# A change to a kernel

A Trainium2 kernel in raw Bass. Each change is traced through the code before it is run; then its result is given, and at the end why.

## The inputs

From the reference program:

~~~python
D_MODEL = 1024
BATCH = 1
SEQ = 256
DEPTH = 2
HEAD_DIM = 64
RWKV_DIM = 3 * D_MODEL // 8
CONV_DIM = D_MODEL // 4
ATTN_DIM = D_MODEL - RWKV_DIM - CONV_DIM
RWKV_HEADS = RWKV_DIM // HEAD_DIM
CONV_GROUPS = CONV_DIM // HEAD_DIM
ATTN_HEADS = ATTN_DIM // HEAD_DIM
DECAY_LORA = 32
ICLR_LORA = 32
VRES_LORA = 16
GATE_LORA = 64
RWKV_IN = 3 * RWKV_DIM + DECAY_LORA + ICLR_LORA + GATE_LORA
CONV_IN = 3 * CONV_DIM
ATTN_IN = 3 * ATTN_DIM
N_IN = RWKV_IN + CONV_IN + ATTN_IN
CONV_WIDTH = 3
DILATED_PATTERNS = ((128, 1), (512, 4), (2048, 16))
ATTN_BLOCK = 128
DIL_SPAN = ATTN_BLOCK * 16
ROPE_THETA = 10000.0
D_FF = 3584
N_EXPERTS = 8
TOP_K = 2
MOE_BLOCK = 128
N_DENSE = (DEPTH + 1) // 2
N_MOE = DEPTH // 2
NORM_EPS = 1e-6
GN_EPS = 64e-5
kernel_name = 'hybrid_rwkv7_shortconv_dilatedattn_moe'
~~~

The reference program's inputs, by name, type and shape:

~~~text
x: float32 [1, 256, 1024]
mix_norm: float32 [2, 1024]
w_in: float32 [2, 1024, 3200]
tshift_mu: float32 [2, 1280]
vres_w_in: float32 [1, 1024, 16]
vres_mu: float32 [1, 16]
vres_v0: float32 [1, 384]
vres_v2: float32 [1, 16, 384]
decay_w0: float32 [2, 384]
decay_w2: float32 [2, 32, 384]
iclr_a0: float32 [2, 384]
iclr_a2: float32 [2, 32, 384]
gate_g2: float32 [2, 64, 384]
k_k: float32 [2, 384]
k_a: float32 [2, 384]
r_k: float32 [2, 6, 64]
ln_x_w: float32 [2, 384]
ln_x_b: float32 [2, 384]
conv_w: float32 [2, 3, 256]
conv_out_norm: float32 [2, 4, 64]
q_norm: float32 [2, 64]
k_norm: float32 [2, 64]
attn_out_norm: float32 [2, 6, 64]
w_o: float32 [2, 1024, 1024]
ffn_norm: float32 [2, 1024]
dense_wg: float32 [1, 1024, 3584]
dense_wu: float32 [1, 1024, 3584]
dense_wd: float32 [1, 3584, 1024]
router: float32 [1, 1024, 8]
moe_wg: float32 [1, 8, 1024, 3584]
moe_wu: float32 [1, 8, 1024, 3584]
moe_wd: float32 [1, 8, 3584, 1024]
~~~

## The kernel

This version passes the check below. Parts that the changes do not touch are left out, as marked.

~~~python
from contextlib import ExitStack
import numpy as np
import concourse.bass as bass
from concourse import mybir
F32 = mybir.dt.float32
F32R = mybir.dt.float32r
I32 = mybir.dt.int32
U32 = mybir.dt.uint32
U8 = mybir.dt.uint8
ALU = mybir.AluOpType
ACT = mybir.ActivationFunctionType
AX = mybir.AxisListType
P = 128
D = 1024
T = 256
L = 2
KT = D // P
RW = 384
NRT = RW // P
HEADS = 6
# ... lines 21 to 23 left out
NE = 8
C = 64
NC = T // C
CW = 512
NJ = F // CW
HALF = KT * CW // 2
SLOTS = 6
FIRST_OVER = 4
# ... lines 32 to 43 left out
N_CONST = _at
# ... lines 45 to 51 left out
N_PARAM = _at
def constant_tables():
# ... lines 54 to 80 left out
    bias = np.where(seen > 0, np.log(np.maximum(seen, 1)), -1e30)
# ... lines 82 to 93 left out
    masks = np.zeros((P, 2, 6, C), np.float32)
    for lev in range(6):
        b = 1 << lev
        near = in_chunk // (2 * b) == col // (2 * b)
        masks[:, 0, lev] = near & (in_chunk // b % 2 == 1) & (col // b % 2 == 0)
        masks[:, 1, lev] = near & (in_chunk // b % 2 == 0) & (col // b % 2 == 1)
    return c, masks.reshape(P, -1)
def decoder_trunk(nc, x, consts, masks, params, lora, vres_v2, w_in, vres_w, w_o, dense_wg, dense_wu, dense_wd,
                  router, gains, moe_wg, moe_wu, moe_wd, h_rows, out):
    with ExitStack() as ctx:
        def sem(name):
            return ctx.enter_context(nc.semaphore(name))
        ring = ctx.enter_context(nc.sbuf_tensor("ring", [P, SLOTS, HALF], F32))
        ARENA = 26100
        arena = ctx.enter_context(nc.sbuf_tensor("arena", [P, ARENA], F32))
        mask8 = ctx.enter_context(nc.sbuf_tensor("mask8", [P, 12 * C], U8))
# ... lines 110 to 121 left out
        psum = ctx.enter_context(nc.psum_tensor("bank", [P, 8, 512], F32))
        bank = [psum[:, b, :] for b in range(8)]
# ... lines 124 to 135 left out
        cst = keep.take(N_CONST)
        prm = keep.take(L * N_PARAM)
        lora_w = keep.take(L * RW).rearrange("p (l n) -> p l n", l=L)
        v2w = keep.take(RW)
        vres_wt = keep.take(KT * 16).rearrange("p (k n) -> p k n", k=KT)
        router_w = keep.take(KT * NE).rearrange("p (k n) -> p k n", k=KT)
        xT = keep.take(KT * T).rearrange("p (k t) -> p k t", k=KT)
        hT = keep.take(KT * T).rearrange("p (k t) -> p k t", k=KT)
# ... lines 144 to 149 stand in the diff
        v_att = keep.take(2 * RW).rearrange("p (b n) -> p b n", b=2)
        v_first = keep.take(NRT * T).rearrange("p (i t) -> p i t", i=NRT)
# ... lines 152 to 171 left out
        over = Region(ring[:, FIRST_OVER:SLOTS, :].rearrange("p s n -> p (s n)"), (SLOTS - FIRST_OVER) * HALF)
# ... lines 173 to 185 left out
        tok_k = hT.rearrange("p k t -> p (k t)")[:, 0:2 * RW]
# ... lines 187 to 189 left out
        x_slots = moe.take(D)
        yg = moe.take(D)
# ... lines 192 to 198 left out
        x_tok = moe.take(2 * D).rearrange("p (b d) -> p b d", b=2)
        h_tok = moe.take(2 * D).rearrange("p (b d) -> p b d", b=2)
        gain_rows = spare[:, 0:D]
# ... lines 202 to 205 left out
        mask_in = sq_qk.rearrange("p k t -> p (k t)")[:, 0:12 * C]
# ... lines 207 to 210 left out
        def const(name, rows=P):
            at, n = CONST_COLS[name]
            return cst[0:rows, at:at + n]
        def param(l, name, i=0):
            at = l * N_PARAM + PARAM_COLS[name][0] + i
            return prm[:, at:at + 1]
# ... lines 217 to 239 left out
        ident = const("ident")
        ones = const("ones")
        selin = const("selin").rearrange("p (t m) -> p t m", t=6)
# ... lines 243 to 249 stand in the diff
        ring_in = [sem(f"ring_in{s}") for s in range(SLOTS)]
        hi_ready = sem("hi_ready")
        lo_ready = sem("lo_ready")
# ... lines 253 to 258 stand in the diff
        rt_ready = sem("rt_ready")
        eps_set = sem("eps_set")
# ... lines 261 to 267 left out
        mask_set = sem("mask_set")
        rn_ready = sem("rn_ready")
        h_ready = sem("h_ready")
# ... lines 271 to 345 left out
        x_ffn = sem("x_ffn")
# ... lines 347 to 428 left out
        for l in range(L):
# ... lines 430 to 437 left out
                stream += [("o", l, ch, hf, (wo_done, 4 * l + 2 * (ch + 1))) for hf in range(2)]
            if l == 0:
# ... lines 440 to 446 stand in the diff
            filled[at_slot] += 1
            slot_of.append(at_slot)
            count_of.append(16 * filled[at_slot])
            before.append(user[at_slot])
            user[at_slot] = n
            at_slot = (at_slot + 1) % SLOTS
# ... lines 453 to 455 left out
        FILLS = PER_E // SLOTS
        assert PER_E % SLOTS == 0
        e_slot = [(at_slot + i) % SLOTS for i in range(PER_E)]
        PIECES_E = 2 * PER_E
        e_count = [16 * (filled[e_slot[i]] + i // SLOTS + 1) for i in range(PER_E)]
        e_before = [user[e_slot[i]] for i in range(SLOTS)]
# ... lines 462 to 465 left out
            return ring[:, slot, :].rearrange("p (i c) -> p i c", i=2)
        SUM_BANKS = (7, 5, 3, 5)
# ... lines 468 to 483 stand in the diff
                    return sp.dma_start(half_rows(slot), w[r0:r0 + 2 * P, :].rearrange("(i p) n -> p i n", p=P))
                lo, hi = CW * j, min(CW * (j + 1), w.shape[1])
                rows = w[hf * 4 * P:(hf + 1) * 4 * P, lo:hi]
                return sp.dma_start(half_cols(slot)[:, :, 0:hi - lo], rows.rearrange("(k p) n -> p k n", p=P))
            def mixers_done(l):
                sp.wait_ge(y_out, l + 1)
                sp.wait_ge(att_out, NRT * (l + 1))
            for n, (kind, l, j, hf, _) in enumerate(stream):
                slot = slot_of[n]
                if before[n] is not None:
                    sp.wait_ge(*stream[before[n]][4])
                    if stream[before[n]][0] == "in" and kind != "in" and slot >= FIRST_OVER:
# ... lines 496 to 501 stand in the diff
                fetch(kind, e_slot[i], w[e], j, hf).then_inc(ring_in[e_slot[i]], 16)
            AHEAD = EXPERT.index(("d", 0, 0)) + 1
            def moe_pass(p):
                base = MOE0 // 2 + p * NE * PER_E
                for i in range(SLOTS):
                    if p:
                        sp.wait_ge(lo_ready, 2 * (base + i - SLOTS + 1))
                    else:
                        sp.wait_ge(*stream[e_before[i]][4])
                        if e_slot[i] >= FIRST_OVER:
                            mixers_done(L - 1)
                    load_expert(0, i)
                for i in range(SLOTS, AHEAD):
                    sp.wait_ge(lo_ready, 2 * (base + i - SLOTS + 1))
                    load_expert(0, i)
                with sp.Fori(0, NE - 1) as e:
                    done = e * PIECES_E + 2 * base
                    for i in range(AHEAD, PER_E + AHEAD):
                        sp.wait_ge(lo_ready, done + 2 * (i - SLOTS + 1))
                        load_expert(e + i // PER_E, i % PER_E)
                for i in range(AHEAD, PER_E):
                    sp.wait_ge(lo_ready, 2 * (base + (NE - 1) * PER_E + i - SLOTS + 1))
                    load_expert(NE - 1, i)
            moe_pass(0)
            sp.wait_ge(flag_ready, 1)
            over_full = sp.value_load(flag[0:1, 0:1])
            with sp.If(over_full > 0):
                moe_pass(1)
        @block.gpsimd
        def _(pool):
# ... lines 532 to 536 left out
            def convolution(l):
# ... lines 538 to 540 left out
                for i in range(2):
                    last = pool.tensor_scalar(cy[:, i, :], cu[:, i, :], param(l, "conv_w", 4 + i), None, ALU.mult)
                then(last)
                for back in (1, 2):
                    for i in range(2):
                        then(pool.tensor_scalar(conv_tmp[:, back:T], cu[:, i, 0:T - back],
                                                param(l, "conv_w", 2 * (2 - back) + i), None, ALU.mult))
                        then(pool.tensor_tensor(cy[:, i, back:T], cy[:, i, back:T], conv_tmp[:, back:T], ALU.add))
# ... lines 549 to 555 stand in the diff
                pool.tensor_copy(by_six(invT), spread(eye, 2 * HEADS)).then_inc(inv_init, 1)
                for n, mask in ((1, "strict"), (2, "incl")):
# ... lines 558 to 590 left out
                moe_pass(1)
        @block.tensor
# ... lines 593 to 615 stand in the diff
                if k == KT - 1:
                    last.then_inc(ss_ready, 1)
            def spread_rms(n):
                pe.wait_ge(ms_ready, n + 1)
                for b in range(2):
                    last = mm(bank[SUM_BANKS[n]][:, T + b * P:T + (b + 1) * P], rms[:, b:b + 1].to_broadcast([P, P]), ident)
                last.then_inc(rn_ready, 1)
            def norm(n):
                for k in range(KT):
                    sum_squares(n, k)
                spread_rms(n)
# ... lines 627 to 639 left out
            def project(l, place, kind, n, first, final, u):
# ... lines 641 to 651 left out
                for k in range(KT):
# ... lines 653 to 657 left out
                    elif kind == "cm":
                        c0 = n % 4 * P
                        last = mm(b[:, 0:T], w[:, c0:c0 + P], hT[:, k, :], k == 0, k == KT - 1)
                    elif kind == "vres":
                        last = mm(b[0:16, 0:T], vres_wt[:, k, :], hT[:, k, :], k == 0, k == KT - 1)
                    else:
                        last = mm(b[:, 0:P], hT[:, k, n * P:(n + 1) * P], w[:, 0:P], k == 0, k == KT - 1)
# ... lines 665 to 926 left out
            def turn_probs(l, h):
# ... lines 928 to 931 left out
                for b in range(3):
                    last = pe.transpose(bank[3][:, b * P:(b + 1) * P], probs[a % 2][:, b * P:(b + 1) * P], ident)
# ... lines 934 to 941 left out
            def turn_rows(i):
                pe.wait_ge(wo_added, 4 * (L - 1) + i + 1)
                for k in (2 * i, 2 * i + 1):
                    for b in range(2):
                        last = pe.transpose(bank[ROWS_BANKS[k // 4][b]][:, k % 4 * P:(k % 4 + 1) * P],
                                            xT[:, k, b * P:(b + 1) * P], ident)
# ... lines 948 to 950 left out
                for k in ((), range(4), (4, 5), (6, 7))[i]:
                    for b in range(2):
                        last = pe.matmul(bank[1][:, b * NE:(b + 1) * NE], xT[:, k, b * P:(b + 1) * P], router_w[:, k, :],
# ... lines 954 to 956 left out
            def turn_output(l):
                pe.wait_ge(on_ready, l + 1)
                pe.wait_ge(o_ready, HEADS * l + HEADS)
                for i in range(NRT):
                    for b in range(2):
                        at = i % 2 * T + b * P
                        last = pe.transpose(bank[(4, 3)[i // 2]][:, at:at + P],
                                            o_tok[:, b, 2 * i:2 * i + 2, :].rearrange("p h d -> p (h d)"), ident)
# ... lines 965 to 972 stand in the diff
                    for i in range(6):
                        last = mm(bank[5 + i // 2][:, i % 2 * T:i % 2 * T + T], const("rot"), pT[:, 16 + i, :])
                    last.then_inc(rot_done, 1)
                def lora_wa():
                    pe.wait_ge(rope_ready, l + 1)
                    pe.wait_ge(lora_act, l + 1)
                    pe.wait_ge(inputs_in, 16 * N_INPUTS)
# ... lines 980 to 989 left out
                for u, unit in enumerate(us):
                    ch = CHUNKS[unit[0]]
                    at = unit[1:3]
                    if ch in TOGETHER:
                        if unit[3]:
                            project_together(l, ch, [v[1:3] for v in us if v[0] == unit[0]], u, HOOKS.get(ch, {}))
# ... lines 996 to 1001 stand in the diff
                        pe.wait_ge(lora_kept, LORA0[l] + LORAS[l])
                        pe.wait_ge(hs_sq, l + 1)
# ... lines 1004 to 1026 left out
                if l == 0:
                    spread_rms(1)
# ... lines 1029 to 1070 left out
            def moe_pass(p):
# ... lines 1072 to 1096 left out
                def column_chunk(kind, j, at1):
# ... lines 1098 to 1100 left out
                    for q in range(4):
                        pe.wait_ge(lo_ready, at1 * PIECES_E + (MOE0 + 4 * place_of[(kind, j)] + q + 1))
                        for i in range(2):
                            k = 2 * q + i
                            ks, cs = slice(k * P, (k + 1) * P), slice(i * CW, (i + 1) * CW)
# ... lines 1106 to 1108 left out
                def turn(j, at1):
# ... lines 1110 to 1112 left out
                    for i in range(4):
                        last_ = pe.transpose(bank[6][:, i * P:(i + 1) * P], act_b[j % 2][:, i * P:(i + 1) * P],
                                             ident)
                    last_.then_inc(at_done, 1)
                def down(j, at1):
                    pe.wait_ge(at_low, at1 * NJ + (j + 1))
                    for q in range(4):
                        pe.wait_ge(lo_ready, at1 * PIECES_E + (MOE0 + 4 * place_of[("d", j)] + q + 1))
                        for hf in range(2):
                            ks, cs = slice(q * P, (q + 1) * P), slice(hf * CW, (hf + 1) * CW)
                            last_ = three(bank[4 + hf][:, :], at_hi[:, j % 2, ks], at_lo[:, j % 2, ks],
# ... lines 1124 to 1160 left out
        def _(act):
            steps = [0]
            def then(ins):
                steps[0] += 1
                ins.then_inc(act_step, 1)
# ... lines 1166 to 1181 stand in the diff
                for q in pieces:
                    n = halves[("in", l, ch, q // 2)]
                    if q % 2 == 0:
                        act.wait_ge(ring_in[slot_of[n]], count_of[n])
                    act.wait_ge(pc_free, IN0[l, ch] + q + 1)
                    copy(w_hi[:, q, :], ring[:, slot_of[n], q % 2 * PIECE:(q % 2 + 1) * PIECE]).then_inc(hi_ready, 1)
            def keep_rows(hf):
                act.wait_ge(pe_turned, hf + 1)
                for b in range(2):
                    copy(x_tok[:, b, 512 * hf:512 * (hf + 1)], bank[ROWS_BANKS[hf][b]][:, :]).then_inc(act_turned, 1)
            def norm(n, ready, between=None, then_keep=None):
                done, base, tiles = ready
                if n == 2:
                    between(range(0, 3))
                for i in range(KT // tiles):
                    act.wait_ge(done, base + i + 1)
                    ks = slice(tiles * i, tiles * (i + 1))
# ... lines 1199 to 1215 stand in the diff
            def keep_unit(l, kind, n):
                u = [v[1:3] for v in units(l)].index((kind, n))
                act.wait_ge(unit_done, SINGLE0[l] + [v[1:3] for v in singles(l)].index((kind, n)) + 1)
                b = bank[bank_place(l, u)[0]]
                if kind == "cm":
                    ins = copy(pT[:, n, :], b[:, 0:T])
                elif kind == "vres":
                    ins = copy(pv[0:16, :], b[0:16, 0:T])
                else:
                    ins = copy(v_att[:, n, 2 * P:3 * P], b[:, 0:P])
                ins.then_inc(unit_kept, 1)
            def keep_pair(l, ch, kind, n):
# ... lines 1228 to 1230 left out
                copy(pT[:, n:n + 2, :] if kind == "cm" else v_att[:, 0:2, 0:2 * P], b).then_inc(unit_kept, 2)
            def keep_lora(l, n, o, banks, func, bias):
                act.wait_ge(lora_done, LORA0[l] + n + 1)
                for i in range(NRT):
                    src = bank[banks[i // 2]][:, i % 2 * T:i % 2 * T + T]
                    if bias:
                        last = act.activation(o[:, i, :], src, func, bias=param(l, bias, i))
                    else:
                        last = copy(o[:, i, :], src)
                last.then_inc(lora_kept, 1)
            def recurrence(l):
                def keep_tok(n, o, b):
                    act.wait_ge(tok_done, 8 * l + n + 1)
                    copy(o, bank[b][:, 0:RW]).then_inc(tok_kept, 1)
                def keep_raw(n, b0):
                    act.wait_ge(gram_done, 6 * l + (4, 6)[n])
                    for e in range(2):
                        last = copy(half(gram[1 + n], e), bank[b0 + e][:, 0:QUAD])
# ... lines 1249 to 1254 left out
                for lev in range(1, 6):
                    if lev >= 2:
                        keep_probs(l, lev - 2)
                    for e in range(2):
                        act.wait_ge(lt_done, 10 * l + 2 * (lev - 1) + e + 1)
                        copy(half(lt, e), bank[e][:, 0:QUAD]).then_inc(lt_kept, 1)
# ... lines 1261 to 1270 left out
                for u in range(2):
                    act.wait_ge(lv_done, 2 * l + u + 1)
                    copy(lv[:, u * RW:(u + 1) * RW], bank[u][:, 0:RW]).then_inc(lv_kept, 1)
# ... lines 1274 to 1277 left out
                copy(p1[C:P, 0:RW], bank[4][C:P, 0:RW]).then_inc(p1_kept, 1)
                act.wait_ge(p1_done, 2 * l + 2)
                copy(p1[:, RW:2 * RW], bank[5][:, 0:RW]).then_inc(p1_kept, 1)
# ... lines 1281 to 1292 left out
                act.activation(conv_rms, conv_rms, ACT.Sqrt).then_inc(conv_root, 1)
# ... lines 1294 to 1296 left out
                act.activation(small[:, 96:108], small[:, 96:108], ACT.Sqrt, bias=eps, scale=1.0 / HD).then_inc(on_root, 1)
                keep_cross(3)
                act.wait_ge(bonus_ready, l + 1)
                for i in range(NRT):
                    last = act.activation(bonus[:, i, :], bonus[:, i, :], ACT.Identity, bias=param(l, "ln_b", i))
                last.then_inc(bonus_biased, 1)
                act.wait_ge(ot_done, l + 1)
                for i in range(NRT):
                    act.activation(pT[:, 16 + i, :], bank[(4, 3)[i // 2]][:, i % 2 * T:i % 2 * T + T], ACT.Identity,
                                   scale=param(l, "out_g", i)).then_inc(att_out, 1)
                act.wait_ge(gn_var, l + 1)
                act.activation(small[:, 64:76], small[:, 64:76], ACT.Sqrt, bias=gn_eps, scale=1.0 / HD).then_inc(gn_root, 1)
            def output_squares(l, h):
                act.wait_ge(o_ready, HEADS * l + h + 1)
                for b in range(2):
                    last = act.activation(o_sq[:, b, h, :], o_tok[:, b, h, :], ACT.Square,
                                          accum_out=small[:, 96 + b * HEADS + h:97 + b * HEADS + h])
                last.then_inc(o_squared, 1)
            def exponentials(l, h):
                a = HEADS * l + h
                act.wait_ge(mx_ready, a + 1)
                for b, cols in enumerate((slice(0, P), slice(P, 3 * P))):
                    pr = probs[a % 2][:, cols]
                    at_ = 2 * (a % 2) + b
                    last = act.activation(pr, pr, ACT.Exp, bias=small[:, 80 + at_:81 + at_],
                                          accum_out=small[:, 84 + at_:85 + at_])
                last.then_inc(ex_done, 1)
            def keep_probs(l, h):
                act.wait_ge(tp_done, HEADS * l + h + 1)
                copy(probs_t, bank[3][:, 0:3 * P]).then_inc(tp_kept, 1)
            def dense_split(kind, j, pieces=range(4)):
                for q in pieces:
# ... lines 1329 to 1332 left out
                    copy(w_hi[:, q, :], ring[:, slot_of[n], q % 2 * PIECE:(q % 2 + 1) * PIECE]).then_inc(
                        hi_ready, 1)
            def split(kind, j, at1, pieces=range(4)):
                for q in pieces:
# ... lines 1337 to 1339 left out
                        act.wait_ge(ring_in[e_slot[h]], at1 * (16 * FILLS) + e_count[h])
                    act.wait_ge(pc_free, at1 * PIECES_E + (MOE0 + c + 1))
# ... lines 1342 to 1349 stand in the diff
                split_in(l, 5, range(3, 4))
                split_in(l, 2, range(0, 3))
                keep_pair(l, 5, "cm", 20)
                act.wait_ge(unit_kept, kept(l, "cm", 21))
                act.wait_ge(mask_set, 1)
                act.activation(sq_qk, pT[:, 16:22, :], ACT.Square).then_inc(qk_sq, 1)
                keep_pair(l, 5, "va", 0)
                split_in(l, 2, range(3, 4))
# ... lines 1358 to 1362 left out
                split_in(l, 0, range(0, 3))
                keep_pair(l, 2, "cm", 8)
                keep_pair(l, 2, "cm", 10)
                act.wait_ge(lora_ready, l + 1)
                act.activation(lora_in[0:32, :], lora_in[0:32, :], ACT.Tanh)
# ... lines 1368 to 1374 stand in the diff
                keep_pair(l, 0, "cm", 0)
                keep_pair(l, 0, "cm", 2)
# ... lines 1377 to 1379 left out
                for kind, n in [("cm", n) for n in (4, 5, 6, 7, 12, 13, 14, 15)]:
                    keep_unit(l, kind, n)
                    if (kind, n) == ("cm", 5):
                        act.wait_ge(cs_ready, l + 1)
                        then(act.activation(inv_w.rearrange("p i (c t) -> p i c t", c=NC), w65[:, :, :, 1:C + 1],
                                            ACT.Exp, scale=DECAY))
                        act.activation(w65, w65, ACT.Exp, scale=-DECAY).then_inc(w_ready, 1)
# ... lines 1387 to 1392 left out
                norm(2 * l + 1, (wo_added, 4 * l, 2), lambda pieces: split("g", 0, 0, pieces) if l else dense_split("g", 0, pieces),
                     (lambda: keep_rows(0)) if l else None)
                if l == 0:
                    high_h(1)
                if l == 0:
# ... lines 1398 to 1404 left out
                    def dense_high(j):
# ... lines 1406 to 1409 left out
                        copy(da_parts(j)[0], dense_act).then_inc(da_high, 1)
# ... lines 1411 to 1423 left out
            def write_rows():
# ... lines 1425 to 1427 left out
                act.dma_start(out.rearrange("(b p) d -> p b d", p=P), x_tok).then_inc(out_set, 16)
            def moe_pass(p):
                def gathered(at1):
                    for f in range(2):
                        act.wait_ge(ga_done, at1 * 2 + (f + 1))
                        copy(xg_hi[:, f * CW:(f + 1) * CW], bank[1 + 2 * f][:, :]).then_inc(ga_kept, 1)
# ... lines 1434 to 1438 left out
                def turned(j, at1):
                    act.wait_ge(at_done, at1 * NJ + (j + 1))
                    copy(at_hi[:, j % 2, :], bank[6][:, :]).then_inc(at_kept, 1)
                def expert(e, at1, last_one):
# ... lines 1443 to 1457 left out
                    for hf in range(2):
                        act.activation(yg[:, hf * 512:(hf + 1) * 512], bank[4 + hf][:, :], ACT.Identity,
                                       scale=gate_e).then_inc(yg_kept, 1)
# ... lines 1461 to 1480 left out
        def _(dve):
# ... lines 1482 to 1487 left out
            TS = dve.tensor_scalar
            STT = dve.scalar_tensor_tensor
            def split_in(l, ch, pieces=range(4)):
                for q in pieces:
                    n = halves[("in", l, ch, q // 2)]
                    dve.wait_ge(hi_ready, IN0[l, ch] + q + 1)
                    TT(w_lo[:, q, :], ring[:, slot_of[n], q % 2 * PIECE:(q % 2 + 1) * PIECE],
                       w_hi[:, q, :].bitcast(F32), ALU.subtract).then_inc(lo_ready, 1)
            def h_low_part(n, k):
                dve.wait_ge(h_high, KT * n + k + 1)
# ... lines 1498 to 1505 stand in the diff
                dve.reciprocal(rms, rms).then_inc(ms_ready, 1)
                dve.wait_ge(rn_ready, n + 1)
                for k in range(KT):
# ... lines 1509 to 1523 stand in the diff
                then(TS(t_[0:rows, :, 0:1], p_[0:rows, :, 0:1], -1.0, None, ALU.mult))
                then(TT(t_[0:rows, :, 1:T], p_[0:rows, :, 0:T - 1], p_[0:rows, :, 1:T], ALU.subtract))
                for i in range(n):
                    o = p_[0:rows, i, :] if o_ is None else o_
                    ins = STT(o, t_[0:rows, i, :], mu(i)[0:rows, :], p_[0:rows, i, :], ALU.mult, ALU.add)
                return ins
            def head_factor(n, b, first, second, ops):
                dve.wait_ge(hs_sum, n + 1)
                then(TS(head_rn[0:SEL_ROWS, :], bank[b][0:SEL_ROWS, 0:T], first, second, *ops))
                dve.reciprocal(head_rn[0:SEL_ROWS, :], head_rn[0:SEL_ROWS, :]).then_inc(hs_rec, 1)
            def recurrence(l):
# ... lines 1535 to 1566 left out
                for q in range(2):
                    TS(ta_t.rearrange("p i (u q t) -> p u i q t", u=2, q=2)[:, :, :, q, :],
# ... lines 1569 to 1600 left out
                dve.reciprocal(conv_rms, conv_rms).then_inc(conv_ready, 1)
# ... lines 1602 to 1617 left out
                then(TS(mean, mean, 1.0 / HD, None, ALU.mult))
# ... lines 1619 to 1623 left out
                then(dve.reciprocal(var, var))
# ... lines 1625 to 1627 left out
                for i in range(NRT):
                    last = STT(pT[:, i, :], bank[4 + i // 2][:, i % 2 * T:(i % 2 + 1) * T], param(l, "ln_w", i),
# ... lines 1630 to 1633 left out
            def largest_score(l, h):
                a = HEADS * l + h
                pr = probs[a % 2]
                nmax = small[:, 80 + 2 * (a % 2):82 + 2 * (a % 2)]
# ... lines 1638 to 1640 left out
                if h == HEADS - 1:
                    TS(conv_rms, bank[2][:, 3 * P:3 * P + 8], 1.0 / HD, NORM_EPS, ALU.mult, ALU.add).then_inc(conv_kept, 1)
                STT(pr, bank[2][:, 0:3 * P], HD ** -0.5, const("bias"), ALU.mult, ALU.add).then_inc(sc_read, 1)
# ... lines 1644 to 1646 left out
                TS(nmax, nmax, -1.0, None, ALU.mult).then_inc(mx_ready, 1)
            def keep_output(l, h):
# ... lines 1649 to 1651 left out
                then(dve.reciprocal(small[:, 88 + at_:90 + at_], small[:, 84 + at_:86 + at_]))
                dve.wait_ge(pv_done, a + 1)
                for b in range(2):
                    last = TS(o_tok[:, b, h, :], bank[3][:, 384 + b * HD:384 + (b + 1) * HD],
                              small[:, 88 + at_ + b:89 + at_ + b], None, ALU.mult)
                last.then_inc(o_ready, 1)
                dve.wait_ge(o_ready, a + 1)
            out_ss = small[:, 96:108]
            o12 = o_tok.rearrange("p b h d -> p (b h) d")
            def dense_split(kind, j, pieces=range(4)):
                for q in pieces:
# ... lines 1663 to 1666 left out
            def split(kind, j, at1, pieces=range(4)):
                for q in pieces:
                    c = 4 * place_of[(kind, j)] + q
                    dve.wait_ge(hi_ready, at1 * PIECES_E + (MOE0 + c + 1))
                    raw = ring[:, e_slot[c // 2], c % 2 * PIECE:(c % 2 + 1) * PIECE]
# ... lines 1672 to 1686 stand in the diff
                split_in(l, 0, range(0, 1))
                dve.wait_ge(hs_bc, 2 * l + 1)
                for i in range(6):
                    last = STT(pT[:, 16 + i, :], pT[:, 16 + i, :], param(l, "q_g" if i < 3 else "k_g"),
                               bank[5 + i // 2][:, i % 2 * T:i % 2 * T + T], ALU.mult, ALU.mult)
                last.then_inc(hs_used, 1)
                split_in(l, 0, range(1, 3))
                dve.wait_ge(unit_kept, kept(l, "cm", 9))
                shift(l, pT[:, 9:10, :], lambda i: param(l, "mu", 9), tmp1, lora_in).then_inc(lora_ready, 1)
                dve.wait_ge(lora_ready, l + 1)
                if l:
                    dve.wait_ge(unit_kept, kept(l, "vres", 0))
                    pv3 = pv.rearrange("p (a t) -> p a t", a=1)
                    shift(l, pv3, lambda i: param(l, "vres_mu"), tmp1, None, 16).then_inc(vres_shifted, 1)
# ... lines 1701 to 1708 left out
                split_in(l, 0, range(3, 4))
                split_in(l, 1)
                dve.wait_ge(unit_kept, kept(l, "cm", 2))
                then(shift(l, rT, lambda i: param(l, "mu", i), tmp1))
# ... lines 1713 to 1720 left out
                then(shift(l, kT, lambda i: param(l, "mu", 3 + i), tmp1))
                for i in range(NRT):
                    last = TS(kk[:, i, :], kT[:, i, :], param(l, "k_k", i), None, ALU.mult)
# ... lines 1724 to 1726 left out
                for i in range(NRT):
                    last = TS(tmp2[:, i, :], a_gate[:, i, :], 1.0, param(l, "k_a", i), ALU.subtract, ALU.mult)
                then(last)
                for i in range(NRT):
                    last = STT(kT[:, i, :], tmp2[:, i, :], 1.0, kT[:, i, :], ALU.add, ALU.mult)
                then(last)
                for i in range(NRT):
                    last = STT(tmp2[:, i, :], rT[:, i, :], param(l, "r_k", i), kT[:, i, :], ALU.mult, ALU.mult)
# ... lines 1735 to 1741 left out
                then(TS(head_rn[0:SEL_ROWS, :], bank[4][0:SEL_ROWS, 0:T], 1e-24, None, ALU.max))
                dve.reciprocal(head_rn[0:SEL_ROWS, :], head_rn[0:SEL_ROWS, :]).then_inc(hs_rec, 1)
# ... lines 1744 to 1766 left out
                for j in range(4):
# ... lines 1768 to 1771 left out
                    if j < 2:
                        pieces = range(2 * j, 2 * j + 2)
# ... lines 1774 to 1778 left out
                if l == 0:
# ... lines 1780 to 1807 left out
                    for i in range(4):
                        TT(xT[:, 2 * i:2 * i + 2, :], xT[:, 2 * i:2 * i + 2, :],
                           bank[4 + i][:, :].rearrange("p (k t) -> p k t", k=2), ALU.add).then_inc(x_ffn, 1)
                    dve.wait_ge(x_ffn, 4)
# ... lines 1812 to 1833 left out
            dve.wait_ge(rt_ready, 4)
            then(dve.reciprocal(rms, rms))
            TT(e2, e2, rms, ALU.mult).then_inc(route_act, 1)
# ... lines 1837 to 1857 left out
            TS(flag[:, :], cmax, float(P), None, ALU.is_gt).then_inc(flag_ready, 1)
# ... lines 1859 to 1938 left out
def kernel(**inputs):
# ... lines 1940 to 1949 left out
    params = np.concatenate([
# ... lines 1951 to 1955 left out
    consts, masks = constant_tables()
    arrays = {
# ... lines 1958 to 1962 left out
        "router": a["router"][0], "gains": np.tile(a["ffn_norm"][L - 1], (P, 1)), "moe_wg": a["moe_wg"][0], "moe_wu": a["moe_wu"][0], "moe_wd": a["moe_wd"][0],
# ... lines 1964 to 1975 left out
~~~

## The check

Each version is built for the chip and then run in the instruction-level simulator with its race detector on. The run must end, and the outputs must be finite and agree with the reference within bounds. A version can fail by a data race, a semaphore race, a deadlock, NaN or inf, wrong values, a read of memory that it has not written, or a refusal by the build. The simulator fills memory that was never written with NaN and refuses most reads of bytes that still belong to an earlier tile. The race detector takes semaphore waits and drains, with what follows from them, as order. Queue order serves between TensorE's matmuls and transposes, except in the row-tile case below; on another engine it does not order a compute instruction's write after an earlier compute instruction's read, whatever the distance. It also counts as data races, when nothing orders them, two engines on one PSUM bank and 32-partition quadrant, reads included; two matmuls from different row tiles of one tiling mode into one bank and quadrant; and two Pool instructions in which different Q7 cores both read or both write the same 16 partitions, the cores being counted from each operand's start partition. A wait on an engine's compute instruction covers its earlier compute instructions. Most reads of SBUF or PSUM bytes last written under another tensor's name are refused, padding included.

## Change 1, to the kernel above

~~~diff
--- before.py
+++ after.py
@@ -144,6 +144,7 @@
         small = keep.take(320)
         rms, eps, gn_eps = small[:, 300:302], small[:, 302:303], small[:, 303:304]
         conv_rms = small[:, 304:312]
+        x_sums, root_of = small[:, 312:314], small[:, 314:315]
         top_gap = small[:, 160:162]
         phase = keep.at
         pT = keep.take(22 * T).rearrange("p (k t) -> p k t", k=22)
@@ -243,7 +244,7 @@
         selout = const("selout", SEL_ROWS).rearrange("p (t m) -> p t m", t=6)
         lmask = mask8[:, :].rearrange("p (a l m) -> p a l m", a=2, l=6)
         eye = const("eye")
-        x_in = sem("x_in")
+        x_in = [sem(f"x_in{b}") for b in range(2)]
         ident_in = sem("ident_in")
         consts_in = sem("consts_in")
         inputs_in = sem("inputs_in")
@@ -253,6 +254,8 @@
         pc_free = sem("pc_free")
         x_turned = sem("x_turned")
         x_kept = sem("x_kept")
+        x_left = sem("x_left")
+        params_in = sem("params_in")
         sq_ready = sem("sq_ready")
         ss_ready = sem("ss_ready")
         ms_ready = sem("ms_ready")
@@ -440,7 +443,7 @@
                 for place, (kind, j) in enumerate(ORDER):
                     stream += [(kind, l, j, hf, (lo_ready, DENSE0 + 4 * place + 2 * hf + 2)) for hf in range(2)]
         slot_of, count_of, before = [], [], []
-        filled, user, at_slot = [0] * SLOTS, [None] * SLOTS, 0
+        filled, user, at_slot = [0] * SLOTS, [None] * SLOTS, FIRST_OVER
         for n, item in enumerate(stream):
             if item[0] == "o" and stream[n - 1][0] == "in":
                 at_slot = 0
@@ -468,16 +471,17 @@
         WO_BANKS = (0, 1, 6, 7)
         TURN_AT = 2
         ROWS_BANKS = ((2, 3), (4, 0))
+        TURN_BANKS = (2, 3, 4, 5)
         N_INPUTS = 5
         RWKV = range(0, NRT)
         y_tiles = [0, 1, 2, 10, 11, 16, 17, 18]
         block = ctx.enter_context(nc.Block())
         @block.sync
         def _(sp):
-            sp.dma_start(x_tok, x.rearrange("(b p) d -> p b d", p=P)).then_inc(x_in, 16)
+            sp.dma_start(x_tok[:, 0, :], x[0:P, :]).then_inc(x_in[0], 16)
             sp.dma_start(cst[:, 0:2 * P], consts[:, 0:2 * P]).then_inc(ident_in, 16)
-            sp.dma_start(cst[:, 2 * P:N_CONST], consts[:, 2 * P:N_CONST]).then_inc(consts_in, 16)
-            sp.dma_start(prm, params).then_inc(consts_in, 16)
+            sp.dma_start(x_tok[:, 1, :], x[P:2 * P, :]).then_inc(x_in[1], 16)
+            sp.dma_start(prm, params).then_inc(params_in, 16)
             def fetch(kind, slot, w, j, hf):
                 if kind == "d":
                     r0 = CW * j + hf * 2 * P
@@ -496,6 +500,14 @@
                         mixers_done(l)
                 w = {"in": w_in[l], "o": w_o[l], "g": dense_wg[0], "u": dense_wu[0], "d": dense_wd[0]}[kind]
                 fetch(kind, slot, w, j, hf).then_inc(ring_in[slot], 16)
+                if n == 1:
+                    sp.dma_start(cst[:, 2 * P:N_CONST], consts[:, 2 * P:N_CONST]).then_inc(consts_in, 16)
+                if n == 3:
+                    sp.dma_start(mask_in, masks).then_inc(inputs_in, 16)
+                    sp.dma_start(lora_w, lora.rearrange("l p n -> p l n")).then_inc(inputs_in, 16)
+                    sp.dma_start(v2w[0:16, :], vres_v2).then_inc(inputs_in, 16)
+                    sp.dma_start(vres_wt, vres_w.rearrange("(k p) n -> p k n", p=P)).then_inc(inputs_in, 16)
+                    sp.dma_start(router_w, router.rearrange("(k p) n -> p k n", p=P)).then_inc(inputs_in, 16)
             def load_expert(e, i):
                 kind, j, hf = EXPERT[i]
                 w = {"g": moe_wg, "u": moe_wu, "d": moe_wd}[kind]
@@ -549,7 +561,8 @@
                 then(pool.tensor_tensor(cy, cy, cb, ALU.mult))
                 pool.tensor_tensor(cu, cy, cy, ALU.mult).then_inc(conv_squared, 1)
             pool.wait_ge(ident_in, 16)
-            pool.wait_ge(consts_in, 32)
+            pool.wait_ge(params_in, 16)
+            pool.wait_ge(consts_in, 16)
             for l in range(L):
                 pool.wait_ge(unit_done, SINGLE0[l] + SINGLE[l])
                 pool.tensor_copy(by_six(inv), spread(eye, 2 * HEADS)).then_inc(inv_init, 1)
@@ -593,23 +606,24 @@
         def _(pe):
             def mm(out_, lhsT, rhs, start=True, stop=True):
                 return pe.matmul(out_, lhsT, rhs, start=start, stop=stop)
-            pe.wait_ge(x_in, 16)
             pe.wait_ge(ident_in, 16)
-            for i in range(4):
-                for k in range(2):
-                    for b in range(2):
+            for b in range(2):
+                pe.wait_ge(x_in[b], 16)
+                for i in range(4):
+                    for k in range(2):
                         c0 = k * T + b * P
-                        last = pe.transpose(bank[i][:, c0:c0 + P], x_tok[:, b, (2 * i + k) * P:(2 * i + k + 1) * P],
-                                            ident)
+                        last = pe.transpose(bank[TURN_BANKS[i]][:, c0:c0 + P],
+                                            x_tok[:, b, (2 * i + k) * P:(2 * i + k + 1) * P], ident)
                         if i == k == b == 0:
                             last.then_inc(pc_free, PIECES)
-                last.then_inc(x_turned, 1)
+                    if b:
+                        last.then_inc(x_turned, 1)
             def three(out_, a_hi, a_lo, b_hi, b_lo, first, final, **kw):
                 pe.matmul(out_, a_hi, b_hi, start=first, stop=False, **kw)
                 pe.matmul(out_, a_hi, b_lo, start=False, stop=False, **kw)
                 return pe.matmul(out_, a_lo, b_hi, start=False, stop=final, **kw)
             def sum_squares(n, k):
-                pe.wait_ge(sq_ready, KT * n + k + 1)
+                pe.wait_ge(sq_ready, KT * (n - 1) + k + 1)
                 for b in range(2):
                     last = pe.matmul(bank[SUM_BANKS[n]][:, b:b + 1], hT[:, k, b * P:(b + 1) * P], ones[:, 0:1],
                                      start=k == b == 0, stop=k == KT - 1, skip_group_check=True)
@@ -965,8 +979,7 @@
                 last.then_inc(ot_done, 1)
             for l in range(L):
                 if l == 0:
-                    norm(0)
-                    pe.wait_ge(consts_in, 32)
+                    spread_rms(0)
                 us = units(l)
                 def turn_heads():
                     pe.wait_ge(hs_used, 2 * l + 1)
@@ -996,6 +1009,7 @@
                         continue
                     project(l, *unit, u)
                     if ch == 6 and unit[4]:
+                        pe.wait_ge(consts_in, 16)
                         pe.wait_ge(qk_sq, l + 1)
                         head_sum(2 * l, [sq_qk[:, i, :] for i in range(6)], 4)
                     if at == ("cm", 7):
@@ -1166,16 +1180,8 @@
                 act.wait_ge(act_step, steps[0])
             def copy(o, i, **kw):
                 return act.activation(o, i, ACT.Copy, **kw)
-            act.dma_start(mask_in, masks).then_inc(inputs_in, 16)
-            act.dma_start(lora_w, lora.rearrange("l p n -> p l n")).then_inc(inputs_in, 16)
-            act.dma_start(v2w[0:16, :], vres_v2).then_inc(inputs_in, 16)
-            act.dma_start(vres_wt, vres_w.rearrange("(k p) n -> p k n", p=P)).then_inc(inputs_in, 16)
-            act.dma_start(router_w, router.rearrange("(k p) n -> p k n", p=P)).then_inc(inputs_in, 16)
-            for i in range(4):
-                act.wait_ge(x_turned, i + 1)
-                copy(xT[:, 2 * i:2 * i + 2, :].rearrange("p k t -> p (k t)"), bank[i][:, :]).then_inc(x_kept, 1)
-            def high_h(n):
-                for k in range(KT):
+            def high_h(n, ks=range(KT)):
+                for k in ks:
                     act.wait_ge(h_ready, KT * n + k + 1)
                     copy(h_hi[:, k, :], hT[:, k, :]).then_inc(h_high, 1)
             def split_in(l, ch, pieces=range(4)):
@@ -1199,17 +1205,32 @@
                     act.activation(hT[:, ks, :], xT[:, ks, :], ACT.Square).then_inc(sq_ready, tiles)
                     if n % 2 and i < 2:
                         between(range(2 * i, 2 * i + 2))
-                if n == 0:
-                    between(range(0, 2))
                 if n == 2:
                     between(range(3, 4))
                 if then_keep:
                     then_keep()
                 act.wait_ge(ss_ready, n + 1)
+                act.activation(rms, bank[SUM_BANKS[n]][:, 0:2], ACT.Sqrt, bias=eps, scale=1.0 / D).then_inc(rt_ready, 1)
+            def first_norm():
                 act.wait_ge(eps_set, 1)
-                act.activation(rms, bank[SUM_BANKS[n]][:, 0:2], ACT.Sqrt, bias=eps, scale=1.0 / D).then_inc(rt_ready, 1)
-                if n == 0:
-                    between(range(2, 4))
+                act.activation(root_of, eps, ACT.Sqrt)
+                scratch = hT.rearrange("p (b k) t -> p b (k t)", b=2)
+                for b in range(2):
+                    act.wait_ge(x_in[b], 16)
+                    last = act.activation(scratch[:, b, :], x_tok[:, b, :], ACT.Square, accum_out=x_sums[:, b:b + 1])
+                last.then_inc(ss_ready, 1)
+                act.wait_ge(ss_ready, 1)
+                act.activation(rms, x_sums, ACT.Sqrt, bias=eps, scale=1.0 / D).then_inc(rt_ready, 1)
+                split_in(0, 4, range(0, 1))
+                for i in range(2, 4):
+                    act.wait_ge(x_turned, i + 1)
+                    copy(xT[:, 2 * i:2 * i + 2, :].rearrange("p k t -> p (k t)"),
+                         bank[TURN_BANKS[i]][:, :]).then_inc(x_left, 1)
+                split_in(0, 4, range(1, 2))
+                high_h(0, range(0, 4))
+                split_in(0, 4, range(2, 3))
+                high_h(0, range(4, 8))
+                split_in(0, 4, range(3, 4))
             def root(n):
                 act.wait_ge(hs_rec, n + 1)
                 act.activation(head_rn[0:SEL_ROWS, :], head_rn[0:SEL_ROWS, :], ACT.Sqrt).then_inc(hs_root, 1)
@@ -1342,8 +1363,11 @@
                     raw = ring[:, e_slot[h], c % 2 * PIECE:(c % 2 + 1) * PIECE]
                     copy(w_hi[:, q, :], raw).then_inc(hi_ready, 1)
             for l in range(L):
-                norm(2 * l, (x_ffn, 0, 2) if l else (x_kept, 0, 2), lambda pieces: split_in(l, 4, pieces))
-                high_h(2 * l)
+                if l:
+                    norm(2, (x_ffn, 0, 2), lambda pieces: split_in(1, 4, pieces))
+                    high_h(2)
+                else:
+                    first_norm()
                 split_in(l, 5, range(0, 3))
                 keep_pair(l, 4, "cm", 16)
                 keep_pair(l, 4, "cm", 18)
@@ -1368,7 +1392,7 @@
                 act.activation(lora_in[64:128, :], lora_in[64:128, :], ACT.Sigmoid).then_inc(lora_act, 1)
                 split_in(l, 0, range(3, 4))
                 split_in(l, 1, range(0, 1))
-                act.wait_ge(consts_in, 32)
+                act.wait_ge(params_in, 16)
                 keep_lora(l, 0, sig_w, (4, 5), ACT.Sigmoid, "w0")
                 keep_lora(l, 1, a_gate, (6, 7), ACT.Sigmoid, "a0")
                 split_in(l, 1, range(1, 4))
@@ -1498,8 +1522,6 @@
                 TT(h_lo[:, k, :], hT[:, k, :], h_hi[:, k, :].bitcast(F32), ALU.subtract).then_inc(h_low, 1)
             def norm(n, l, gain):
                 rn = bank[SUM_BANKS[n]][:, T:2 * T]
-                if n == 0:
-                    split_in(l, 4, range(0, 2))
                 if n == 2:
                     split_in(l, 4, range(3, 4))
                 dve.wait_ge(rt_ready, n + 1)
@@ -1509,15 +1531,32 @@
                     STT(hT[:, k, :], xT[:, k, :], param(l, gain, k), rn, ALU.mult, ALU.mult).then_inc(h_ready, 1)
                     if k:
                         h_low_part(n, k - 1)
-                    if n == 0 and k == 4:
-                        split_in(l, 4, range(2, 3))
                 h_low_part(n, KT - 1)
-                if n == 0:
-                    split_in(l, 4, range(3, 4))
-                if n == 0:
-                    dve.wait_ge(inputs_in, 16 * N_INPUTS)
-                    dve.tensor_copy(mask8[:, :], mask_in).then_inc(mask_set, 1)
                 dve.wait_ge(h_ready, KT * (n + 1))
+            def first_norm():
+                def keep_x(i):
+                    dve.wait_ge(x_turned, i + 1)
+                    TS(xT[:, 2 * i:2 * i + 2, :].rearrange("p k t -> p (k t)"), bank[TURN_BANKS[i]][:, :], 1.0, None,
+                       ALU.mult).then_inc(x_kept, 1)
+                keep_x(0)
+                dve.wait_ge(rt_ready, 1)
+                dve.reciprocal(rms, rms).then_inc(ms_ready, 1)
+                keep_x(1)
+                split_in(0, 4, range(0, 1))
+                dve.wait_ge(rn_ready, 1)
+                dve.wait_ge(x_kept, 2)
+                for k in range(KT):
+                    if k == 4:
+                        dve.wait_ge(x_left, 2)
+                    STT(hT[:, k, :], xT[:, k, :], param(0, "mix_norm", k), bank[SUM_BANKS[0]][:, T:2 * T], ALU.mult,
+                        ALU.mult).then_inc(h_ready, 1)
+                    if k:
+                        h_low_part(0, k - 1)
+                    if k in (2, 6):
+                        split_in(0, 4, range(k // 4 + 1, k // 4 + 2))
+                h_low_part(0, KT - 1)
+                split_in(0, 4, range(3, 4))
+                dve.wait_ge(h_ready, KT)
             def shift(l, p_, mu, t_, o_=None, rows=P):
                 n = p_.shape[1]
                 t_ = t_[:, 0:n, :]
@@ -1672,15 +1711,21 @@
                     TT(w_lo[:, q, :], raw, w_hi[:, q, :].bitcast(F32), ALU.subtract).then_inc(lo_ready, 1)
             dve.memset(gn_eps, GN_EPS)
             dve.memset(eps, NORM_EPS).then_inc(eps_set, 1)
-            dve.wait_ge(ident_in, 16)
-            dve.wait_ge(consts_in, 32)
+            dve.wait_ge(params_in, 16)
             for l in range(L):
-                norm(2 * l, l, "mix_norm")
+                if l:
+                    norm(2, l, "mix_norm")
+                else:
+                    first_norm()
                 rT, kT, vT = pT[:, 0:3, :], pT[:, 3:6, :], pT[:, 6:9, :]
                 if l:
                     gain0 = N_PARAM * l + PARAM_COLS["ffn_norm"][0]
                     TT(router_w, router_w, stretch(prm[:, gain0:gain0 + KT], NE), ALU.mult).then_inc(router_set, 1)
                 split_in(l, 5)
+                if l == 0:
+                    dve.wait_ge(inputs_in, 16 * N_INPUTS)
+                    dve.tensor_copy(mask8[:, :], mask_in).then_inc(mask_set, 1)
+                    dve.wait_ge(consts_in, 16)
                 split_in(l, 2, range(0, 3))
                 head_factor(2 * l, 4, 1.0 / HD, NORM_EPS, (ALU.mult, ALU.add))
                 split_in(l, 2, range(3, 4))
~~~

### Trace

1. The hunks, in order.
   - `x_sums` is `small[:, 312:314]` and `root_of` is `small[:, 314:315]`, inside `small` (320 columns).
   - `x_in` becomes two semaphores; `x_left` and `params_in` are new.
   - The stream starts at slot `FIRST_OVER` = 4. `TURN_BANKS` = (2, 3, 4, 5).
   - SP loads x in two halves, loads `prm` on `params_in`, `consts` after n == 1, and the five inputs after n == 3.
   - Pool waits on `params_in` 16 and `consts_in` 16.
   - PE transposes b-outermost into banks 2 to 5. `sum_squares` waits on `KT * (n - 1) + k + 1`. `norm(0)` becomes `spread_rms(0)`, and the `consts_in` wait moves to ch 6.
   - ACT loses its DMAs and x copies, gains `first_norm`, and waits on `params_in` before `keep_lora`.
   - DVE gains its own `first_norm`; the mask copy and the `consts_in` wait move behind `split_in(l, 5)`.

2. Slots. N_IN is 1280 + 768 + 1152 = 3200, so there are 7 chunks and 14 "in" halves. Layer 0 now uses 4,5,0,1,2,3,4,5,0,1,2,3,4,5. Does the last chunk in slots 4 and 5 collide with what `over` holds there? The "o" reset gives slots 0 to 3, then the dense stream has 3·7·2 = 42 halves from slot 4, and 42 mod 6 = 0. Layer 1 therefore began at slot 4 in the passing code too, with the same pattern and the same per-layer mixer code. The "o" reset also keeps the dense slots, layer 1 and `e_slot` as they were. `count_of` and `before` are recomputed. The first dense half in slot 4 has `before` of kind "in" and calls `mixers_done(0)`. Nothing breaks.

3. Start-up DMAs. Could `mask_in` (in `sq_qk`) now meet other data? Its old DMA had no wait either, so anything touching those bytes before the `inputs_in` wait would already have been unordered. The DVE wait on `inputs_in` is now behind chunk 5's splits, so newly unordered work includes chunk 5's `w_lo` writes and `keep_pair(l, 5, "cm", 20)`. `w_lo` takes pieces 0 to 3, which chunk 4 already wrote before the old wait. pT 20 and 21 are the source of the square into `sq_qk`, a separate operand. The square and the "va" copy follow `act.wait_ge(mask_set, 1)`. The other inputs are weights: the PE wait in `lora_wa` on `16 * N_INPUTS` stands, and `vres` and `router_w` belong to layer 1 or later. Five DMAs share a semaphore, but only the full 80 is waited for, which the Trainium skill's DMA page accepts as complete landing.

4. Constants. `consts_in` now reaches 16, and the printed waits ask 16. PE before ch 6 uses only `ident`, in columns loaded under `ident_in`. The first `selin` use printed is `head_sum` in ch 6, behind the new wait; `rot` in `turn_heads` needs `hs_used`, which comes later. DVE drops `ident_in`, but `x_turned` comes from PE after its `ident_in` wait. In `first_norm` DVE reads only `prm`, after `params_in` 16. Hidden uses of the old names cannot be checked.

5. PE transposes. For b = 0 all four banks get columns 0:128 and 256:384; for b = 1, 128:256 and 384:512. `x_turned` is incremented only for b = 1 after k = 1, giving 1, 2, 3, 4 as banks 2, 3, 4, 5 finish. Is a bank read while PE writes it? DVE reads bank 2 after 1 and bank 3 after 2; ACT reads bank 4 after 3 and bank 5 after 4. PE then writes bank 7 only. No accumulation is open, so interleaved start flags do no harm.

6. When are banks 2 to 5 overwritten? The split products need `h_hi`; its first increment of `h_high` follows both ACT `x_left` copies in the queue, and a wait on it covers them. `h_ready` 1 follows `dve.wait_ge(x_kept, 2)`. The projection's own waits are left out, but it cannot read `h_hi` correctly without that order. Bank 7 is read by DVE for k = 0..7 exactly as before, and `bank_place` is not altered.

7. ACT sums. `eps_set` 1 precedes the dummy Sqrt into `root_of`, which nobody reads. The scratch `[P, 2, 1024]` covers hT without overlap between b = 0 and 1; `x_tok[:, b, :]` is `[P, 1024]`, so shapes agree. Each square has its own `accum_out` column. Is the read of `x_sums` safe on one queue? `act.wait_ge(ss_ready, 1)` follows the increment on the second square and covers the first. DVE overwrites hT only after `rt_ready`, so that write is ordered as well.

8. Counts. `ss_ready` gets 1 from ACT, then PE's increment for norm 1 makes 2, matching `n + 1`; PE's comes causally after ACT's wait, so it cannot meet it. `sq_ready` gets 8 in norm 1, and PE waits 8·0 + 1 to 8; norm 2 waits 9 to 16. `rt_ready`, `ms_ready` and `rn_ready` still receive one each for norm 0.

9. Loop for deadlock. DVE: keep 0, `rt_ready`, reciprocal, keep 1, piece 0, `rn_ready`. ACT delivers `rt_ready` before piece 0 without needing DVE beyond `eps_set`. PE spreads after `ms_ready`. At k = 1 DVE waits `h_high` 1; ACT reaches it after `x_left` 2 and piece 1, needing ring data, `x_turned` 4, `h_ready` 1 from k = 0, and `pc_free`, already raised by PIECES. At k = 2 DVE splits piece 2//4+1 = 1. At k = 4 `x_left` 2 is met, and low part 3 needs `h_high` 4, from the first `high_h` range. At k = 5 low part 4 needs `h_high` 5; ACT gives it after hi piece 2, with `h_ready` 5 already there. At k = 6 DVE splits piece 6//4+1 = 2. Piece 3 is last on both. No cycle.

10. Early writes against x_tok. ACT now writes `w_hi` piece 0 before `x_turned` 3, and DVE writes `w_lo` piece 0, while PE may still read `x_tok`. Do they alias? In norm 3, `keep_rows` fills `x_tok` while `split("g", ...)` fills `w_hi` and the matching `w_lo`, with both live, so they are separate. Ring slots were all filled without waits at the start in the passing code, so they do not alias `x_tok` either. `h_hi` follows `x_turned` 4; `h_lo` follows `h_high`; hT follows `rn_ready`, behind every transpose. pT follows projections.

11. xT. DVE writes tiles 0 to 3 and waits for `x_kept` 2; ACT writes 4 to 7 and DVE waits for `x_left` 2 before k = 4. Each `STT` has one PSUM tensor input. The `TS` by 1.0 from PSUM to SBUF in fp32 is legal and exact. rms is written by ACT, inverted by DVE after `rt_ready`, and read by PE after `ms_ready`.

12. Weighing. No printed access is left unordered, and the arithmetic is the same mean of squares in another order. The riskiest new access is the shared freeing of banks 4 and 5 through ACT, closed by `x_left` preceding `high_h`; next is the slot shift, closed by layer 1's identical pattern. What remains is hidden waits on renamed or recounted semaphores. The forecast is a pass.

Verdict before the run: it passes the check (chance of passing: 85 in 100).

### Result

The version passed the check. It also gave the right result on a Trainium2 chip.

## Why change 1 passed

A near version failed with a semaphore race:

~~~text
SemaphoreRace: Activation (I-9710) waits for semaphore $100 x_in >= 16, which can be met by SP (I-52) (incremented it to 16) and also by SP (I-54) (incremented it to 32): on hardware the wait may pass after either.
~~~

From that version to this one:

~~~diff
--- before.py
+++ after.py
@@ -245,5 +245,5 @@
         lmask = mask8[:, :].rearrange("p (a l m) -> p a l m", a=2, l=6)
         eye = const("eye")
-        x_in = sem("x_in")
+        x_in = [sem(f"x_in{b}") for b in range(2)]
         ident_in = sem("ident_in")
         consts_in = sem("consts_in")
@@ -479,7 +479,7 @@
         @block.sync
         def _(sp):
-            sp.dma_start(x_tok[:, 0, :], x[0:P, :]).then_inc(x_in, 16)
+            sp.dma_start(x_tok[:, 0, :], x[0:P, :]).then_inc(x_in[0], 16)
             sp.dma_start(cst[:, 0:2 * P], consts[:, 0:2 * P]).then_inc(ident_in, 16)
-            sp.dma_start(x_tok[:, 1, :], x[P:2 * P, :]).then_inc(x_in, 16)
+            sp.dma_start(x_tok[:, 1, :], x[P:2 * P, :]).then_inc(x_in[1], 16)
             sp.dma_start(prm, params).then_inc(params_in, 16)
             def fetch(kind, slot, w, j, hf):
@@ -609,5 +609,5 @@
             pe.wait_ge(ident_in, 16)
             for b in range(2):
-                pe.wait_ge(x_in, 16 * b + 16)
+                pe.wait_ge(x_in[b], 16)
                 for i in range(4):
                     for k in range(2):
@@ -1217,5 +1217,5 @@
                 scratch = hT.rearrange("p (b k) t -> p b (k t)", b=2)
                 for b in range(2):
-                    act.wait_ge(x_in, 16 * b + 16)
+                    act.wait_ge(x_in[b], 16)
                     last = act.activation(scratch[:, b, :], x_tok[:, b, :], ACT.Square, accum_out=x_sums[:, b:b + 1])
                 last.then_inc(ss_ready, 1)
~~~

Loading x as two DMAs lets work on rows 0 to 127 start before the rest has landed. The easiest place to break is how the two arrivals are counted.

The near version raised one `x_in` from both DMAs. ACT and PE waited `16 * b + 16`, so 16 for the first half. The message says that `x_in >= 16` can be met by SP (I-52) or by SP (I-54). Only two DMAs raise `x_in`, so these are the loads of `x_tok[:, 0, :]` and `x_tok[:, 1, :]`. The first Square could then read half 0 before it had landed. PE's first transposes had the same wait.

The Trainium skill's DMA page gives the rule: DMAs through one queue are not ordered in completion, and with two in flight on one semaphore, engine increments of the later one can fill the earlier one's count. With both in flight, only the full total, 32, would have been safe.

In the passing version, `x_in = [sem(f"x_in{b}") for b in range(2)]` gives each load its own count. Both `pe.wait_ge(x_in[b], 16)` and `act.wait_ge(x_in[b], 16)` can be met only by the full landing of the half read next. Before the change a single DMA raised `x_in`, so 16 was its total. `params_in` likewise has one source, and the five inputs are awaited only at their total of 80.

The trace in hindsight. The forecast was right, but the deciding point was missed: step 1 only lists that `x_in` becomes two semaphores, and no later step tests it. Step 3 applied the full-total rule only to `inputs_in`.

Step 10 is false in "hT follows `rn_ready`, behind every transpose": ACT squares into `scratch`, a view of hT, after `x_in[b]` alone, so those writes can overlap PE's reads of `x_tok`. The run shows no clash.

Steps 4, 6 and 8 rested in part on left-out lines, and step 6 also on `bank_place`; step 9 took `PIECES` as large enough; step 10 inferred the memory layout. The result closes these doubts for this version. Step 12 ranked banks 4 and 5 as the riskiest access and left `x_in` out.

To carry over. When one DMA is split into parts that are in flight together and consumed separately, check that every wait for a part counts only that part's semaphore, since a partial count on a shared one does not say which part landed.
